# A change to a kernel

A Trainium2 kernel in Tile for eight cores. Each change is traced through the code before it is run; then its result is given, and at the end why.

## The inputs

From the reference program:

~~~python
D_MODEL = 1024
BATCH = 1
SEQ = 512
DEPTH = 2
GRID_W = 64
CTX_LEN = 256
Q_BLOCK = 128
ROPE_THETA = 10000.0
EPS = 1e-6
N_MOD = 6
N_BRANCH = 3
CONV_DIM = 512
CONV_WIDTH = 31
MLA_HEADS = 8
MLA_Q_RANK = 384
MLA_KV_RANK = 256
MLA_NOPE = 64
MLA_ROPE = 32
MLA_V = 64
MLA_QK = MLA_NOPE + MLA_ROPE
GQA_HEADS = 8
GQA_KV_HEADS = 2
GQA_HEAD_DIM = 64
GQA_GROUP = GQA_HEADS // GQA_KV_HEADS
D_FF = 2816
FFN_CONV_WIDTH = 3
MLA_SCALE = MLA_QK ** -0.5
GQA_SCALE = GQA_HEAD_DIM ** -0.5
SECTION_WIDTHS = (2 * CONV_DIM, MLA_Q_RANK, MLA_KV_RANK, MLA_ROPE,
                  GQA_HEADS * GQA_HEAD_DIM, GQA_KV_HEADS * GQA_HEAD_DIM, GQA_KV_HEADS * GQA_HEAD_DIM,
                  N_BRANCH * D_MODEL)
IN_COLS = 2 * CONV_DIM + MLA_Q_RANK + MLA_KV_RANK + MLA_ROPE + (GQA_HEADS + 2 * GQA_KV_HEADS) * GQA_HEAD_DIM + N_BRANCH * D_MODEL
kernel_name = 'hybrid_conv_mla_gqa_dit_trunk'
~~~

The reference program's inputs, by name, type and shape, before any split over the cores:

~~~text
x: bfloat16 [1, 512, 1024]
c: bfloat16 [1, 1024]
ctx: bfloat16 [1, 256, 1024]
c_ctx: bfloat16 [1024]
w_mod: bfloat16 [2, 1024, 6144]
b_mod: bfloat16 [2, 6144]
g_norm1: bfloat16 [2, 1024]
g_norm2: bfloat16 [2, 1024]
w_in: bfloat16 [2, 1024, 5536]
b_gate: bfloat16 [2, 3072]
conv_dw_w: bfloat16 [2, 31, 512]
conv_dw_b: bfloat16 [2, 512]
conv_ln_g: bfloat16 [2, 512]
conv_ln_b: bfloat16 [2, 512]
w_conv_out: bfloat16 [2, 512, 1024]
g_q_a: bfloat16 [2, 384]
w_q_b: bfloat16 [2, 384, 768]
g_kv_a: bfloat16 [2, 256]
w_kv_b: bfloat16 [2, 256, 1024]
g_mla_q: bfloat16 [2, 96]
g_mla_k: bfloat16 [2, 96]
w_mla_o: bfloat16 [2, 512, 1024]
g_gqa_q: bfloat16 [2, 64]
g_gqa_k: bfloat16 [2, 64]
w_gqa_o: bfloat16 [2, 512, 1024]
w_out: bfloat16 [2, 1024, 1024]
w_up: bfloat16 [2, 1024, 5632]
ffn_dw_w: bfloat16 [2, 3, 5632]
ffn_dw_b: bfloat16 [2, 5632]
w_down: bfloat16 [2, 2816, 1024]
~~~

## The kernel

This version passes the check below. Parts that the changes do not touch are left out, as marked.

~~~python
import ml_dtypes
import numpy as np
import concourse.bass as bass
from concourse import mybir
AF = mybir.ActivationFunctionType
ALU = mybir.AluOpType
AX = mybir.AxisListType
BF = mybir.dt.bfloat16
F32 = mybir.dt.float32
F16 = mybir.dt.float16
FR = mybir.dt.float32r
EIGHT = ("core_a", "core_b", "hbm")
EPS = 1e-6
FB = (128, 128, 96)
def input_shard_spec():
    last3 = (None, None, EIGHT)
    last2 = (None, EIGHT)
    return {
        "x": last3, "ctx": last3,
        "g_norm1": last2, "g_norm2": last2,
        "conv_dw_w": last3, "conv_dw_b": last2, "conv_ln_g": last2, "conv_ln_b": last2,
        "w_conv_out": last3,
        "w_mla_o": last3, "w_gqa_o": last3, "w_out": last3,
        "w_down": (None, EIGHT, None),
    }
def rope_tables(rot, rows, cols):
    nf = rot // 4
    inv = 1.0 / (10000.0 ** (np.arange(nf, dtype=np.float32) / nf))
    ar, ac = rows[:, None] * inv, cols[:, None] * inv
    ang = np.concatenate([ar, ar, ac, ac], axis=-1)
    return np.cos(ang).T, np.sin(ang).T
def build_consts():
    eye = np.eye(128, dtype=np.float32)
    sel = np.zeros((128, 2), np.float32)
    sel[0:64, 0] = 1.0
    sel[64:128, 1] = 1.0
    rows = np.repeat(np.arange(8), 64).astype(np.float32)
    cols = np.tile(np.arange(64), 8).astype(np.float32)
    own = np.zeros((8, 96, 192), np.float32)
    own[:, :32, 0:32] = 1.0
    own[:, :32, 64:128] = 1.0
    for rot, c0 in ((32, 0), (64, 64)):
        c, s = (a.T for a in rope_tables(rot, rows, cols))
        s = s.reshape(512, 2, 2, rot // 4) * np.array([-1.0, 1.0], np.float32)[None, None, :, None]
        for h in range(2):
            own[:, 32 + 32 * h:64 + 32 * h, c0:c0 + rot] = c.reshape(2, 8, 32, rot)[h]
            own[:, 32 + 32 * h:64 + 32 * h, c0 + rot:c0 + 2 * rot] = s.reshape(2, 8, 32, rot)[h]
    return (np.concatenate([eye, sel], 1).astype(ml_dtypes.bfloat16), eye, own)
class Stream:
    def __init__(self, i):
        self.i, self.name = i, "cab"[i]
        self.cond = 1 if i == 0 else 0
        self.sl = slice(256 * i, 256 * i + 256)
class Wide:
    def __init__(self, name, a, e):
        self.name, self.n, self.sl = name, e - a, slice(a, e)
        self.o = 0 if name == "c" else 2
        self.nb, self.nh = self.n // 128, self.n // 2
def kernel(tc, ins, outs):
    from contextlib import ExitStack
    with ExitStack() as es:
        K(tc, ins, outs, es).run()
class K:
    def __init__(self, tc, ins, outs, es):
        self.tc, self.nc, self.ins, self.outs = tc, tc.nc, ins, outs
        self.const = es.enter_context(tc.sbuf_pool(name="const", bufs=1))
        self.wp = es.enter_context(tc.sbuf_pool(name="wts", bufs=1))
        self.ex = es.enter_context(tc.sbuf_pool(name="exch", bufs=1))
        self.wk = es.enter_context(tc.sbuf_pool(name="work", bufs=1))
        self.wk2 = es.enter_context(tc.sbuf_pool(name="work2", bufs=2))
        self.wkb = es.enter_context(tc.sbuf_pool(name="workb", bufs=14))
        self.wkf = es.enter_context(tc.sbuf_pool(name="workf", bufs=8))
        self.pb = es.enter_context(tc.psum_pool(name="pbig", bufs=8))
        self.S = [Stream(i) for i in range(3)]
        self.C, self.X = Wide("c", 0, 256), Wide("x", 256, 768)
        self.es = es
        self.nsem = 0
        self.dsts = {}
        self.view = {}
    def big(self, dtype=F32):
        return self.pb.tile([128, 512], F32, name="big", tag="big")
    def small(self, dtype=F32, cols=512):
        return self.pb.tile([128, cols], dtype, name="sml", tag="big")
    def dst(self, name, shape, dtype=F16):
        if name not in self.dsts:
            self.dsts[name] = self.ex.tile(shape, dtype, name=name)
        return self.dsts[name]
    def gather(self, out, in_, pat, rearr=False, sizes=None):
        cc = self.cc
        sem = cc.sems[self.nsem]
        self.nsem += 1
        kw = {"rearrange": pat, "sizes": sizes} if rearr else {"repeat": pat}
        inc = cc.remote_dma_broadcast_einops(out, in_, remote_sem=sem, **kw)
        cc.wait_inc(sem, inc, acquire=[out])
    def rsq(self, out, ssq, scale, n, P=128):
        nc = self.nc
        v = self.wk2.tile([128, 32], F32, name="rsqv")
        nc.vector.tensor_scalar(v[0:P, 0:n], ssq, scale, EPS, ALU.mult, ALU.add)
        nc.gpsimd.tensor_tensor(out, v[0:P, 0:n], self.nhalf[0:P, 0:n], ALU.pow)
    def setup(self):
        nc, ins, const = self.nc, self.ins, self.const
        self.pid = nc.sync.partition_id()
        c1n, eyen, ownn = build_consts()
        d1, de, self.do = (nc.inline_tensor(a, name=n) for a, n in ((c1n, "kc1"), (eyen, "kce"), (ownn, "kco")))
        self.wrm = const.tile([128, 512], BF, name="wrm")
        nc.gpsimd.memset(self.wrm[:], 0.0)
        self.ones32 = const.tile([128, 1], F32, name="ones32")
        nc.vector.memset(self.ones32[:], 1.0)
        self.nhalf = const.tile([128, 32], F32, name="nhalf")
        nc.vector.memset(self.nhalf[:], -0.5)
        self.ones = const.tile([128, 1], BF, name="ones")
        nc.vector.memset(self.ones[:], 1.0)
        thw = const.tile([128, 1], F32, name="thw")
        nc.scalar.activation(thw[:], self.ones32[:], AF.Tanh)
        self.c1 = const.tile([128, 130], BF, name="c1")
        nc.sync.dma_start(out=self.c1[:], in_=d1[:, :])
        self.ident = self.c1[:, 0:128]
        self.selb = self.c1[:, 128:130]
        s1 = const.tile([16, 128], BF, name="s1")
        s1b = const.tile([16, 128], BF, name="s1b")
        xin = self.wk.tile([128, 6, 128], BF, name="xin")
        nc.scalar.dma_start(out=xin[:, 0:2, :], in_=ins["ctx"][0].rearrange("(b p) c -> p b c", p=128))
        nc.scalar.dma_start(out=xin[:, 2:6, :], in_=ins["x"][0].rearrange("(b p) c -> p b c", p=128))
        nc.scalar.dma_start(out=s1[0:8, :], in_=ins["c"][0, :].rearrange("(k p) -> k p", p=128))
        nc.scalar.dma_start(out=s1[8:16, :], in_=ins["c_ctx"][:].rearrange("(k p) -> k p", p=128))
        nc.scalar.dma_start(out=s1b[12:14, :], in_=ins["g_norm1"][:, :])
        nc.scalar.dma_start(out=s1b[14:16, :], in_=ins["g_norm2"][:, :])
        self.wmod = {}
        self.load_wmod0(0, 2, "w_dn")
        nc.sync.dma_start(out=s1b[0:6, :], in_=ins["b_mod"][0, :].rearrange("(j c) -> j c", j=6)[:, bass.ds(self.pid * 128, 128)])
        nc.sync.dma_start(out=s1b[6:12, :], in_=ins["b_mod"][1, bass.ds(self.pid * 768, 768)].rearrange("(k p) -> k p", p=128))
        self.W = {}
        self.setup0()
        self.p1 = const.tile([128, 16], F32, name="p1")
        self.xT = const.tile([128, 768], F32, name="xT")
        px = self.small(BF, 1024)
        for b in range(6):
            nc.tensor.transpose(px[:, b * 128:b * 128 + 128], xin[:, b, :], self.ident)
        sq = self.wkb.tile([128, 512], BF, name="sq", tag="wb")
        sqc = self.wkb.tile([128, 512], BF, name="sq", tag="wb")
        pt = self.small(BF, 1024)
        nc.tensor.transpose(pt[:, 0:16], s1[:, :], self.ident[0:16, 0:16])
        nc.scalar.activation(sqc[:, 0:256], px[:, 0:256], AF.Square)
        nc.scalar.activation(sq[:], px[:, 256:768], AF.Square)
        pc = const.tile([128, 16], F32, name="pcond")
        nc.vector.tensor_copy(pc[:], pt[:, 0:16])
        pc = pc[:]
        th = const.tile([128, 16], F32, name="thc")
        nc.scalar.activation(th[:], pc, AF.Tanh, scale=0.5)
        self.stats("st", [(sqc, 2), (sq, 4)])
        sc = const.tile([128, 16], F32, name="scf")
        nc.vector.scalar_tensor_tensor(sc[:], th[:], 1.0, pc, ALU.add, ALU.mult)
        self.sc = const.tile([128, 8, 2, 2], BF, name="sc")
        scv = sc[:].rearrange("p (s k) -> p k s", s=2)
        nc.vector.tensor_scalar(scv, scv, 0.5, None, ALU.mult)
        nc.vector.tensor_copy(self.sc[:, :, 0, :], scv)
        nc.vector.tensor_tensor(self.sc[:, :, 1, :], scv, self.sc[:, :, 0, :], ALU.subtract)
        nc.vector.tensor_copy(self.xT[:, 0:256], px[:, 0:256])
        nc.vector.tensor_copy(self.xT[:, 256:768], px[:, 256:768])
        pt = self.small(BF, 1024)
        nc.tensor.transpose(pt[:, 0:16], s1b[:, :], self.ident[0:16, 0:16])
        nc.scalar.copy(self.p1[:], pt[:, 0:16])
    def warm(self, n):
        ps = self.big()
        r = self.wrm
        for _ in range(n):
            self.nc.tensor.matmul(ps[:, 0:512], r[:, 0:128], r[:], start=True, stop=True)
    def idents(self):
        nc, const = self.nc, self.const
        self.identr = const.tile([128, 128], FR, name="identr")
        nc.vector.tensor_copy(self.identr[:], self.ident)
        self.identh = const.tile([128, 128], F16, name="identh")
        nc.vector.tensor_copy(self.identh[:], self.ident)
    def idents2(self):
        nc, const = self.nc, self.const
        self.sel = const.tile([128, 2], F16, name="sel")
        nc.vector.tensor_copy(self.sel[:], self.c1[:, 128:130])
        self.identf = const.tile([128, 128], F32, name="identf")
        nc.vector.tensor_copy(self.identf[:], self.ident)
        self.negid = const.tile([128, 128], BF, name="negid")
        nc.gpsimd.tensor_scalar(self.negid[:], self.ident, -1.0, None, ALU.mult)
        for br, P in (("m", 97), ("g", 65)):
            nc.scalar.copy(self.dsts["qk" + br][P - 1:P, 1, :], self.ones32[P - 1:P, :].to_broadcast([1, 768]))
    def load_wmod0(self, b0, b1, tag):
        t = self.wp.tile([128, b1 - b0, 8, 128], BF, name=f"w_mod0{b0}", tag=tag)
        if b0:
            self.hold(t)
        src = self.ins["w_mod"][0].rearrange("(k p) (j c) -> p j k c", p=128, j=6)
        for j in range(b0, b1):
            self.wmod[j] = t[:, j - b0]
            self.nc.sync.dma_start(out=t[:, j - b0], in_=src[:, j, :, bass.ds(self.pid * 128, 128)])
    def load_wmod(self):
        w = self.wmod_1 = self.wp.tile([128, 8, 768], BF, name="w_mod", tag="modup")
        self.hold(w)
        src = self.ins["w_mod"][1].rearrange("(k p) c -> p k c", p=128)
        for k in range(0, 8, 2):
            self.nc.sync.dma_start(out=w[:, k:k + 2, :], in_=src[:, k:k + 2, bass.ds(self.pid * 768, 768)])
    def hold(self, tile):
        ap = tile[:]
        while len(ap.shape) > 2:
            ap = ap[:, 0]
        self.nc.gpsimd.memset(ap[0:1, 0:1], 0.0)
    def param_loads(self):
        nc, ins, const, pid = self.nc, self.ins, self.const, self.pid
        ld = nc.sync.dma_start
        self.s2 = s2 = const.tile([80, 128], BF, name="s2")
        nc.gpsimd.memset(s2[:], 0.0)
        self.s2a = const.tile([10, 128], BF, name="s2a")
        self.s3 = s3 = const.tile([32, 128], BF, name="s3")
        nc.gpsimd.memset(s3[:], 0.0)
        self.gr = gr = const.tile([1, 2, 320], BF, name="grow")
        self.own = const.tile([96, 192], F32, name="own")
        yield
        ld(out=self.own[:], in_=self.do[bass.ds(pid, 1), :, :].rearrange("a p c -> (a p) c"))
        for nm, c0, w in (("g_mla_q", 0, 96), ("g_mla_k", 96, 96), ("g_gqa_q", 192, 64), ("g_gqa_k", 256, 64)):
            yield ld(out=gr[:, :, c0:c0 + w], in_=ins[nm][:, :].unsqueeze(0))
        yield ld(out=self.s2a[0:6, :], in_=ins["g_q_a"][:, :].rearrange("l (b c) -> (l b) c", c=128))
        yield ld(out=self.s2a[6:10, :], in_=ins["g_kv_a"][:, :].rearrange("l (b c) -> (l b) c", c=128))
        for l in range(2):
            yield ld(out=s3[16 * l:16 * l + 15, :], in_=ins["conv_dw_w"][l, 0:30, :].rearrange("(p q) c -> p (q c)", q=2))
            yield ld(out=s3[16 * l + 15:16 * l + 16, 0:64], in_=ins["conv_dw_w"][l, 30:31, :])
        for i, nm in enumerate(("conv_dw_b", "conv_ln_g", "conv_ln_b")):
            yield ld(out=s2[6 + 2 * i:8 + 2 * i, 0:64], in_=ins[nm][:, :])
        yield ld(out=s2[0:6, :], in_=ins["b_gate"][:, :].rearrange("l (b c) -> (l b) c", b=3)[:, bass.ds(pid * 128, 128)])
        for i in range(3):
            off = bass.ds(pid * 352 + 128 * i, FB[i])
            yield ld(out=s2[22 + 12 * i:34 + 12 * i, 0:FB[i]], in_=ins["ffn_dw_w"][:, :, :].rearrange("l t (h c) -> (l t h) c", h=2)[:, off])
            yield ld(out=s2[58 + 4 * i:62 + 4 * i, 0:FB[i]], in_=ins["ffn_dw_b"][:, :].rearrange("l (h c) -> (l h) c", h=2)[:, off])
    def setup2(self):
        nc, const = self.nc, self.const
        pt = self.small(BF, 1024)
        nc.tensor.transpose(pt[:, 0:80], self.s2[:, :], self.ident[0:80, 0:80])
        nc.tensor.transpose(pt[:, 80:112], self.s3[:, :], self.ident[0:32, 0:32])
        self.p2 = const.tile([128, 112], F32, name="p2")
        self.p2h = const.tile([128, 112], F32, name="p2h")
        nc.scalar.copy(self.p2[:], pt[:, 0:112])
        nc.scalar.copy(self.p2[64:128, 6:12], pt[0:64, 6:12])
        nc.gpsimd.tensor_scalar(self.p2h[:], self.p2[:], 0.5, None, ALU.mult)
    def setup1(self):
        nc, const = self.nc, self.const
        pt = self.small(BF, 1024)
        nc.tensor.transpose(pt[:, 0:10], self.s2a[:, :], self.ident[0:10, 0:10])
        self.p2a = const.tile([128, 10], F32, name="p2a")
        nc.scalar.copy(self.p2a[:], pt[:, 0:10])
        self.gb = const.tile([96, 2, 320], F32, name="gb")
        on = const.tile([1, 96], BF, name="onerow")
        nc.gpsimd.memset(on[:], 1.0)
        for l in range(2):
            pg = self.small()
            nc.tensor.matmul(pg[0:96, 0:320], on[:], self.gr[:, l, :], start=True, stop=True)
            nc.scalar.copy(self.gb[:, l, :], pg[0:96, 0:320])
    def setup0(self):
        nc, const = self.nc, self.const
        for br in "mg":
            nc.gpsimd.memset(self.dsts["v" + br][:], 1.0)
        self.y2 = {}
        for S in (self.C, self.X):
            y = const.tile([128, S.n + 32], F16, name="y2" + S.name)
            nc.gpsimd.memset(y[:], 0.0)
            self.y2[S.name] = y
    def P(self, l, nm, i=0, half=False, P=128):
        c = {"bg": 3 * l + i, "dwb": 6 + l, "lng": 8 + l, "lnb": 10 + l, "fw": 22 + i + 6 * l, "fb": 58 + i + 2 * l}[nm]
        t = self.p2h if half else self.p2
        return t[0:P, c:c + 1]
    def mod_tiles(self, l):
        if l not in self.mod:
            self.mod[l] = (self.const.tile([128, 6, 2], F32, name=f"mod{l}"), self.const.tile([128, 2, 2], F32, name=f"modA{l}"),
                           self.const.tile([128, 2], F32, name=f"g1h{l}"))
        return self.mod[l]
    def mod_derive(self, l, b0, b1):
        nc = self.nc
        m, A, g1h = self.mod[l]
        for i, (j, g) in enumerate(((1, 12), (4, 14))):
            if b0 <= j < b1:
                nc.vector.tensor_scalar(A[:, i, :], m[:, j, :], 1.0, self.p1[:, g + l:g + l + 1], ALU.add, ALU.mult)
        if b1 > 2:
            nc.vector.tensor_scalar(g1h[:], m[:, 2, :], 0.5, None, ALU.mult)
    def mods0(self, b0, b1):
        nc = self.nc
        ps = self.small()
        for b in range(b0, b1):
            for k in range(8):
                nc.tensor.matmul(ps[:, 4 * b:4 * b + 4], self.wmod[b][:, k, :], self.sc[:, k].rearrange("p a s -> p (a s)"), start=(k == 0 and b == b0), stop=(k == 7 and b == b1 - 1))
        m, A, g1h = self.mod_tiles(0)
        pv = ps[:, 0:24].rearrange("p (b a s) -> p b a s", a=2, s=2)
        mb = m[:, b0:b1]
        nc.vector.tensor_tensor(mb, pv[:, b0:b1, 0, :], self.p1[:, b0:b1].unsqueeze(2).to_broadcast([128, b1 - b0, 2]), ALU.add)
        nc.vector.tensor_tensor(mb, pv[:, b0:b1, 1, :], mb, ALU.add)
        self.mod_derive(0, b0, b1)
    def mods(self):
        nc = self.nc
        w = self.wmod_1
        ps = self.small()
        for k in range(8):
            for b in range(6):
                nc.tensor.matmul(ps[:, 4 * b:4 * b + 4], w[:, k, 128 * b:128 * b + 128], self.sc[:, k].rearrange("p a s -> p (a s)"), start=(k == 0 and b == 0), stop=(k == 7 and b == 5))
        pay = self.wk.tile([128, 6, 2], F32, name="modpay")
        pv = ps[:, 0:24].rearrange("p (b a s) -> p b a s", a=2, s=2)
        nc.vector.tensor_tensor(pay[:], pv[:, :, 0, :], self.p1[:, 6:12].unsqueeze(2).to_broadcast([128, 6, 2]), ALU.add)
        nc.vector.tensor_tensor(pay[:], pv[:, :, 1, :], pay[:], ALU.add)
        self.gather(self.dsts["modall"][:], pay[:].rearrange("p b s -> p (b s)"), "R p f -> S p R f")
    def mods_own(self):
        nc = self.nc
        m, _, _ = self.mod_tiles(1)
        vpid = nc.vector.partition_id()
        view = self.dsts["modall"][:].rearrange("p r f -> p (r f)").rearrange("p (j r s) -> p j r s", r=8, s=2)
        nc.vector.tensor_copy(m[:].unsqueeze(2), view[:, :, bass.ds(vpid, 1), :])
        self.mod_derive(1, 0, 6)
    def wtile(self, name, shape, hold=True, tag=None):
        t = self.W[name] = self.wp.tile(shape, BF, name=name, tag=tag or name)
        if hold:
            self.hold(t)
        return t
    def win(self, l):
        return self.ins["w_in"][l].rearrange("(k p) c -> p k c", p=128)
    SECS = (("kva", 384, 288), ("qa", 0, 384), ("gk", 1184, 256), ("gq", 672, 512))
    def weights_a0(self, l=0, hold=False, secs=(0, 1)):
        if 0 in secs:
            self.wlat = {}
        for i in secs:
            nm, c0, w = self.SECS[i]
            t = self.wlat[nm] = self.wtile("w_" + nm, [128, 8, w], hold)
            for k in ((0, 4) if w < 512 else (0, 2, 4, 6)):
                e = k + (4 if w < 512 else 2)
                self.nc.sync.dma_start(out=t[:, k:e, :], in_=self.win(l)[:, k:e, 1024 + c0:1024 + c0 + w])
            if l == 0 and nm == "qa":
                for _ in range(7):
                    next(self.plg)
    def weights_a1(self, l, hold):
        nc, ins = self.nc, self.ins
        wkvb = self.wtile("w_kvb", [128, 2, 1024], hold)
        nc.sync.dma_start(out=wkvb[:], in_=ins["w_kv_b"][l].rearrange("(k p) c -> p k c", p=128))
        wqb = self.wtile("w_qb", [128, 3, 768], hold)
        nc.sync.dma_start(out=wqb[:], in_=ins["w_q_b"][l].rearrange("(k p) c -> p k c", p=128))
    def weights_b(self, l, hold):
        nc, pid = self.nc, self.pid
        glu = self.wtile("w_glu", [128, 8, 128], hold)
        for h in range(2):
            nc.sync.dma_start(out=glu[:, :, 64 * h:64 * h + 64], in_=self.win(l)[:, :, bass.ds(pid * 64 + 512 * h, 64)])
    def weights_c(self, l):
        nc, ins, pid = self.nc, self.ins, self.pid
# ... lines 342 to 352 left out
    def weights_d0(self, l):
        nc, ins = self.nc, self.ins
        dn = self.wtile("w_dn", [128, 3, 1024])
        for i in range(3):
            nc.sync.dma_start(out=dn[0:FB[i], i, :], in_=ins["w_down"][l, 128 * i:128 * i + FB[i], :])
    def weights_d(self, l):
        nc, ins, pid = self.nc, self.ins, self.pid
        up = self.wtile("w_up", [128, 8, 2, 352], True, "modup")
        src = ins["w_up"][l].rearrange("(k p) c -> p k c", p=128)
        for k in range(0, 8, 4):
            for h in range(2):
                nc.sync.dma_start(out=up[:, k:k + 4, h, :], in_=src[:, k:k + 4, bass.ds(pid * 352 + 2816 * h, 352)])
    def diags(self, l):
        diag = self.W["diag"] = self.wp.tile([128, 16, 64], BF, name="diag")
        for q in range(2):
            self.nc.vector.tensor_tensor(
                diag[64 * q:64 * q + 64],
                self.ident[64 * q:64 * q + 64, 64 * q:64 * q + 64].unsqueeze(1).to_broadcast([64, 16, 64]),
                self.p2h[64 * q:64 * q + 64, 80 + 16 * l:96 + 16 * l].unsqueeze(2).to_broadcast([64, 16, 64]), ALU.mult)
    def square(self, sl, eng):
        sq = self.wkb.tile([128, 512], BF, name="sq", tag="wb")
        n = sl.stop - sl.start
        xs = self.xT[:, sl]
        if eng == "act":
            self.nc.scalar.activation(sq[:, 0:n], xs, AF.Square)
        else:
            self.nc.vector.tensor_tensor(sq[:, 0:n], xs, xs, ALU.mult)
        return sq
    def stats(self, name, sqs):
        nc = self.nc
        nb = sum(b for _, b in sqs)
        ps = self.small()
        c = 0
        for sq, k in sqs:
            for b in range(k):
                nc.tensor.matmul(ps[:, c:c + 1], sq[:, 128 * b:128 * b + 128], self.ones[:], start=True, stop=True)
                c += 1
        pay = self.wk2.tile([128, 8], F32, name="stpay")
        nc.vector.tensor_copy(pay[:, 0:nb], ps[:, 0:nb])
        self.gather(self.dsts[name][:], pay[:, 0:nb], "R p f -> S p R f")
    def norm_r(self, name, nb):
        nc = self.nc
        ssq = self.wk2.tile([128, 8], F32, name="ssq")
        nc.vector.tensor_reduce(ssq[:, 0:nb], self.dsts[name][:].rearrange("p r b -> p b r"), AX.X, ALU.add)
        v = self.wk2.tile([128, 8], F32, name="rsv")
        nc.vector.tensor_scalar(v[:, 0:nb], ssq[:, 0:nb], 1.0 / 1024, EPS, ALU.mult, ALU.add)
        rb = self.wk2.tile([128, 8], FR, name="rbn", bufs=3)
        nc.gpsimd.tensor_tensor(rb[:, 0:nb], v[:, 0:nb], self.nhalf[:, 0:nb], ALU.pow)
        return rb
    def norm_bc(self, rb, b0):
        nc = self.nc
        bc = self.big()
        for b in range(2):
            nc.tensor.matmul(bc[:, 128 * b:128 * b + 128], rb[:, b0 + b:b0 + b + 1].to_broadcast([128, 128]), self.identr[:], start=True, stop=True)
        return bc
    def norm1(self, l, S, bc):
        nc = self.nc
        m, A, _ = self.mod[l]
        t = self.wkf.tile([128, 512], F32, name="nt", tag="wf")
        nc.vector.scalar_tensor_tensor(t[:, 0:256], self.xT[:, S.sl], A[:, 0, S.cond:S.cond + 1], bc[:, 0:256], ALU.mult, ALU.mult)
        bias = m[:, 0, S.cond:S.cond + 1]
        hv = self.hpay[:, :, :, 32 * S.i:32 * S.i + 32]
        tv = t[:, 0:256].rearrange("p (s c) -> p s c", s=8)
        nc.scalar.activation(hv[:, :, 0, :], tv, AF.Identity, bias=bias)
        return lambda: nc.vector.scalar_tensor_tensor(hv[:, :, 1, :], tv, bias, hv[:, :, 0, :], ALU.add, ALU.subtract)
    def send_h1(self, l, mid=None):
        self.gather(self.dsts["ht"][:], self.hpay[:], "R p S i c -> S p R i c", True)
        if mid:
            mid()
        for i in range(l, 3):
            self.gather(self.dsts["e1"][:, :, 256 * i:256 * i + 256], self.hpay[:, :, 0, 32 * i:32 * i + 32], "R p a c -> S p R (a c)")
    def norm2(self, l, S, bc):
        nc = self.nc
        t = self.wkf.tile([128, 512], F32, name="nt", tag="wf")
        m, A, _ = self.mod[l]
        nc.vector.scalar_tensor_tensor(t[:, 0:256], self.xT[:, S.sl], A[:, 1, S.cond:S.cond + 1], bc[:, 0:256], ALU.mult, ALU.mult)
        h = self.wk.tile([128, 256], F16, name="hown" + S.name)
        nc.scalar.activation(h[:], t[:, 0:256], AF.Identity, bias=m[:, 3, S.cond:S.cond + 1])
        self.gather(self.dsts["e2"][:, :, S.sl], h[:], "R p c -> S p R c")
    def rope_gains(self, l):
        nc = self.nc
        self.tab = {}
        for nm, g0, nope, rot, c0 in (("mq", 0, 64, 32, 0), ("mk", 96, 64, 32, 0), ("gq", 192, 0, 64, 64), ("gk", 256, 0, 64, 64)):
            d = nope + rot
            g = self.gb[:, l, g0:g0 + d]
            C = self.wk.tile([96, d], F32, name="tc" + nm)
# ... lines 439 to 441 left out
            Sn = self.wk.tile([96, rot], F32, name="ts" + nm)
# ... lines 443 to 445 left out
            for h in range(2):
                nc.gpsimd.tensor_tensor(sv[:, :, h, :], ov[:, :, h, :], gv[:, :, 1 - h, :], ALU.mult)
            self.tab[nm] = (C, Sn)
    def rope(self, out, src, nm, nh, nope, tab=None):
        nc = self.nc
        C, Sn = tab or self.tab[nm]
        d = C.shape[1]
        rot = d - nope
        nc.vector.tensor_tensor(out, src, C[:, :].unsqueeze(1).to_broadcast([96, nh, d]), ALU.mult)
        sw = self.wkf.tile([96, 512], F32, name="sw", tag="wf")
# ... lines 456 to 462 left out
    def qkv(self, l):
        nc, W = self.nc, self.W
        ht = self.dsts["ht"]
        T = 96
        def sec(nm):
            w = self.wlat[nm]
            wd = w.shape[2]
            ps = self.big()
            for k in range(8):
                for i in range(2):
                    nc.tensor.matmul(ps[0:T, 0:wd], ht[:, k, i, :], w[:, k, :], start=(k == 0 and i == 0), stop=(k == 7 and i == 1))
            return ps
        ms = self.wk.tile([T, 32], F32, name="ms")
        rs = self.wk.tile([T, 32], F32, name="rs")
        ep = self.wk.tile([T, 32], F32, name="ep")
        new = lambda nm, dt=F32, w=512: self.wkf.tile([T, w], dt, name=nm, tag="wf")
        def rsqrt(a, b):
            nc.vector.tensor_scalar(ep[:, a:b], ms[:, a:b], EPS, None, ALU.add)
            nc.gpsimd.tensor_tensor(rs[:, a:b], ep[:, a:b], self.nhalf[0:T, a:b], ALU.pow)
        def bc(ap, h, d):
            return ap.unsqueeze(2).to_broadcast([T, h, d])
        def tr(src, h, d, ps, c):
            nc.tensor.matmul(ps[0:d, c * T:c * T + T], src[:, h, :], self.identr[0:T, 0:T], start=True, stop=True)
        heads = lambda ap, d: ap.rearrange("p (h d) -> p h d", d=d)
        pkva = sec("kva")
# ... lines 488 to 495 left out
        la = self.wk.tile([T, 640], F32, name="latn")
        nc.scalar.activation(la[:, 0:384], pqa[0:T, 0:384], AF.Identity, scale=rs[:, 0:1])
        nc.vector.tensor_scalar(la[:, 384:640], pkva[0:T, 0:256], rs[:, 1:2], None, ALU.mult)
        kr = self.wk.tile([T, 32], F32, name="krt")
# ... lines 500 to 502 left out
        vp = self.wk.tile([T, 8, 64], F16, name="vpay", tag="vpay", bufs=2)
# ... lines 504 to 506 left out
        nc.vector.tensor_reduce(ms[:, 28:30], heads(sq[:, 0:128], 64), AX.X, ALU.add)
        self.gather(self.dsts["vg"][:, :, 0:64], vp[:], "R (b p) S c -> S (R p) b c", True, dict(p=16))
        tk = self.wk.tile([T, 2, 64], F32, name="tgk")
        self.rope(tk[:], heads(pgk[0:T, 0:128], 64), "gk", 2, 0)
# ... lines 511 to 516 left out
        l32 = self.wk.tile([128, 5, T], F32, name="l32")
        lh = self.wk.tile([128, 2, 5, T], F16, name="lath")
# ... lines 519 to 542 left out
        trk = self.wk.tile([T, 2, 64], FR, name="trgk")
# ... lines 544 to 551 left out
        vp = self.wk.tile([T, 8, 64], F16, name="vpay", tag="vpay", bufs=2)
        for b in range(2):
            nc.scalar.copy(vp[:, 4 * b:4 * b + 4, :], pk[b][:, :, 64:128])
        self.gather(self.dsts["vm"][:, :, 0:64], vp[:], "R (b p) S c -> S (R p) b c", True, dict(p=16))
        for c, s_ in sqs:
            nc.vector.tensor_reduce(ms[:, c:c + 4], s_, AX.X, ALU.add)
        yield "up"
        gp = self.wk.tile([64, 8, 2, T], FR, name="gpay", tag="xp", bufs=2)
        ps = self.big()
        for h in range(2):
            tr(trk, h, 64, ps, h)
        nc.scalar.copy(gp[:, :, 1, :].rearrange("p (a g) c -> p a g c", a=2), ps[0:64, 0:2 * T].rearrange("p (a c) -> p a c", a=2).unsqueeze(2).to_broadcast([64, 2, 4, T]))
        for b in range(2):
            ps = self.big()
            for h in range(4):
                tr(trq, 4 * b + h, 64, ps, h)
            nc.scalar.copy(gp[:, 4 * b:4 * b + 4, 0, :], ps[0:64, 0:4 * T].rearrange("p (h c) -> p h c", h=4))
        self.gather(self.dsts["qkg"][0:64], gp[:], "R d S s (b p) -> S d s (b R p)", True, dict(p=16))
        tk = []
        for b in range(2):
            t = heads(new("tmk")[:, 0:256], 64)
            nc.vector.tensor_tensor(t, pk[b][:, :, 0:64], Ck[:, 0:64].unsqueeze(1).to_broadcast([T, 4, 64]), ALU.mult)
            tk.append(t)
        for b in range(2):
            s_ = heads(new("sqmq")[:, 0:384], 96)
            nc.scalar.activation(s_, pq[b], AF.Square, scale=96 ** -0.5)
            nc.vector.tensor_reduce(ms[:, 4 + 4 * b:8 + 4 * b], s_, AX.X, ALU.add)
        nc.vector.tensor_scalar(ms[:, 12:20], ms[:, 12:20], ms[:, 2:3], None, ALU.add)
        rsqrt(4, 20)
        yield "gqa"
        tm = []
        for b in range(2):
            t = heads(new("tmq")[:, 0:384], 96)
            self.rope(t, pq[b], "mq", 4, 64)
            tm.append(t)
        trm, trm2 = [], []
        for b in range(2):
            o = heads(new("trmk", FR)[:, 0:384], 96)
            r = rs[:, 12 + 4 * b:16 + 4 * b]
            nc.vector.tensor_tensor(o[:, :, 0:64], tk[b], bc(r, 4, 64), ALU.mult)
            nc.vector.tensor_tensor(o[:, :, 64:96], kr[:].unsqueeze(1).to_broadcast([T, 4, 32]), bc(r, 4, 32), ALU.mult)
            trm2.append(o)
        for b in range(2):
            o = heads(new("trmq", FR)[:, 0:384], 96)
            nc.vector.tensor_tensor(o, tm[b], bc(rs[:, 4 + 4 * b:8 + 4 * b], 4, 96), ALU.mult)
            trm.append(o)
        yield "mla"
        mp = self.wk.tile([96, 8, 2, T], FR, name="mlapay", tag="xp", bufs=2)
        for i, src in ((1, trm2), (0, trm)):
            for b in range(2):
                ps = self.big()
                for h in range(4):
                    tr(src[b], h, 96, ps, h)
                dst, sv = mp[:, 4 * b:4 * b + 4, i, :], ps[0:96, 0:4 * T].rearrange("p (h c) -> p h c", h=4)
                if b:
                    nc.vector.tensor_copy(dst, sv)
                else:
                    nc.scalar.copy(dst, sv)
        self.gather(self.dsts["qkm"][0:96], mp[:], "R d S s (b p) -> S d s (b R p)", True, dict(p=16))
    def att_max(self, S, br):
        nc = self.nc
        P = 96 if br == "m" else 64
        qk = self.dsts["qk" + br]
        q0 = S.sl.start
        parts = ((0, 256),) if S.cond else ((0, 384), (384, 768))
        mx = self.wk2.tile([128, 2, 2], F32, name="mx")
        nm = self.wk2.tile([128, 2], BF, name="nm", bufs=4)
        for b in range(2):
            for j, (a, e) in enumerate(parts):
                ps = self.big()
                nc.tensor.matmul(ps[:, 0:e - a], qk[0:P, 0, q0 + 128 * b:q0 + 128 * b + 128], qk[0:P, 1, a:e], start=True, stop=True)
                nc.vector.reduce_max(nm[:, b:b + 1] if S.cond else mx[:, b, j:j + 1], ps[:, 0:e - a], axis=AX.X)
        if not S.cond:
            nc.vector.tensor_reduce(nm[:], mx[:], AX.X, ALU.max)
        return nm
    def att_row(self, S, br, nm):
        nc = self.nc
        P = 96 if br == "m" else 64
        pm = self.small()
        for b in range(2):
            nc.tensor.matmul(pm[P:P + 1, 128 * b:128 * b + 128], nm[:, b:b + 1], self.negid[:], start=True, stop=True, tile_position=(0, P))
        nc.scalar.copy(self.dsts["qk" + br][P:P + 1, 0, S.sl], pm[P:P + 1, 0:256])
    def att_main(self, S, br):
        nc = self.nc
        scale = 96 ** -0.5 if br == "m" else 64 ** -0.5
        qk, va = self.dsts["qk" + br], self.dsts["v" + br]
        nch = 2 if S.cond else 6
        po = self.big()
        pts = []
        def pv(b):
            for q in range(2):
                nc.tensor.matmul(po[:, 65 * q:65 * q + 65], pts[b][:, 128 * q:128 * q + 128], va[:, b, 0:65], start=(b == 0 and q == 0), stop=(b == nch - 1 and q == 1))
        for b in range(nch):
            ps = self.big()
            nc.tensor.matmul(ps[:, 0:256], qk[:, 1, 128 * b:128 * b + 128], qk[:, 0, S.sl], start=True, stop=True)
            p = self.wkb.tile([128, 512], BF, name="p", tag="wb")
            nc.scalar.activation(p[:, 0:256], ps[:, 0:256], AF.Exp, scale=scale)
            pts.append(p)
            if b >= 2:
                pv(b - 2)
        for b in range(max(0, nch - 2), nch):
            pv(b)
        return po
    def att_norm(self, po):
        nc = self.nc
        ov = po[:, 0:130].rearrange("p (q d) -> p q d", d=65)
        rc = self.wk2.tile([128, 2, 1], F32, name="rc")
        nc.vector.reciprocal(rc[:], ov[:, :, 64:65])
        o = self.wk2.tile([128, 2, 64], F16, name="onorm", bufs=3)
        nc.vector.tensor_tensor(o[:], ov[:, :, 0:64], rc[:].to_broadcast([128, 2, 64]), ALU.mult)
        return o
    def att_out(self, S, br, o, opay):
        nc = self.nc
        o0 = 0 if br == "m" else 64
        pt = self.small(F16, 1024)
        for q in range(2):
            nc.tensor.transpose(pt[o0:o0 + 64, 128 * q:128 * q + 128], o[:, q, :], self.identh[:])
        nc.scalar.copy(opay[o0:o0 + 64, :].rearrange("p (r b t) -> p b r t", r=8, t=16),
                       pt[o0:o0 + 64, 0:256].rearrange("p (b r t) -> p b r t", r=8, t=16))
    def proj(self, ps, w, c0, M, h, n):
        for k in range(8):
            self.nc.tensor.matmul(ps[0:M, 0:n], w[:, k, c0:c0 + M], h[:, k, :], start=(k == 0), stop=(k == 7))
    def conv_glu(self, l, S):
        nc, W = self.nc, self.W
        n, nh = S.n, S.nh
        ps = self.big()
        self.proj(ps, W["w_glu"], 0, 128, self.dsts["e1"][:, :, S.sl], n)
        th = self.wkb.tile([64, 512], F16, name="gth", tag="wb")
        nc.scalar.activation(th[:, 0:n], ps[64:128, 0:n], AF.Tanh, scale=0.5)
        y = self.y2[S.name]
        nc.vector.scalar_tensor_tensor(y[0:64, 15:15 + n], th[:, 0:n], 1.0, ps[0:64, 0:n], ALU.add, ALU.mult)
        nc.vector.tensor_copy(y[64:128, 14:14 + n], y[0:64, 15:15 + n])
    def conv_taps(self, l, S):
        nc, W = self.nc, self.W
        n, nh = S.n, S.nh
        y = self.y2[S.name]
        pc = self.big()
        for t in range(16):
            for hf in range(2):
                nc.tensor.matmul(pc[64 * hf:64 * hf + 64, 0:nh], W["diag"][:, t, :], y[:, 2 * t + nh * hf:2 * t + nh * hf + nh], start=(t == 0), stop=(t == 15))
        yb = self.wk.tile([128, nh], F16, name="yb" + S.name)
        sq = self.wk2.tile([128, 256], BF, name="ysq")
        nc.scalar.activation(yb[:], pc[:, 0:nh], AF.Identity, bias=self.P(l, "dwb"))
        nc.scalar.activation(sq[:, 0:nh], pc[:, 0:nh], AF.Square, bias=self.P(l, "dwb"))
        st = self.small()
        hb = nh // 128
        for i, (t, sel) in enumerate(((yb, self.sel), (sq, self.selb))):
            for b in range(hb):
                c = i * S.nb + 2 * b
                nc.tensor.matmul(st[:, c:c + 2], t[:, 128 * b:128 * b + 128], sel, start=True, stop=True)
        nc.vector.tensor_copy(self.lnpay[:, :, S.o:S.o + S.nb], st[:, 0:2 * S.nb].rearrange("p (i b) -> p i b", i=2))
        if S.o:
            self.gather(self.dsts["ln"][:], self.lnpay[:].rearrange("p i b -> p (i b)"), "R p f -> S p R f")
        return yb
    def conv_r(self):
        nc = self.nc
        s = self.wk2.tile([128, 2, 6], F32, name="lns")
        nc.vector.tensor_reduce(s[:].rearrange("p i b -> p (i b)"), self.dsts["ln"][:].rearrange("p r b -> p b r"), AX.X, ALU.add)
        d = nc.vector
        v = self.wk2.tile([128, 4, 6], F32, name="lnv4")
        mu, mq, va, r = (v[:, k] for k in range(4))
        d.tensor_scalar(s[:], s[:], 1.0 / 512, None, ALU.mult)
        d.tensor_tensor(mq, s[:, 0], s[:, 0], ALU.mult)
        d.tensor_tensor(va, s[:, 1], mq, ALU.subtract)
        d.tensor_scalar(va, va, 0.0, EPS, ALU.max, ALU.add)
        nc.gpsimd.tensor_tensor(r, va, self.nhalf[:, 0:6], ALU.pow)
        rb = self.wk2.tile([128, 2, 6], F16, name="lnrb")
        d.tensor_copy(rb[:, 0], r)
        d.scalar_tensor_tensor(rb[:, 1], r, -1.0, s[:, 0], ALU.mult, ALU.mult)
        return rb
    def conv_b(self, l, S, yb, rb):
        nc = self.nc
        n, nh, nb = S.n, S.nh, S.nb
        hb = nh // 128
        bc = self.big()
        for i in range(2):
            for hf in range(2):
                for b in range(hb):
                    c = S.o + 2 * b + hf
                    nc.tensor.matmul(bc[64 * hf:64 * hf + 64, i * nh + 128 * b:i * nh + 128 * b + 128], rb[:, i, c:c + 1].to_broadcast([128, 64]), self.identh, start=True, stop=True)
        t = self.wkf.tile([128, 512], F32, name="lnt", tag="wf")
        nc.vector.tensor_tensor(t[:, 0:nh], yb[:], bc[:, 0:nh], ALU.mult)
        nc.vector.tensor_tensor(t[:, 0:nh], t[:, 0:nh], bc[:, nh:2 * nh], ALU.add)
        v = self.wkf.tile([128, 512], F32, name="lnv", tag="wf")
        nc.vector.tensor_scalar(v[:, 0:nh], t[:, 0:nh], self.P(l, "lng", half=True), self.P(l, "lnb", half=True), ALU.mult, ALU.add)
        th = self.wkf.tile([128, 512], F32, name="lnth", tag="wf")
        nc.scalar.activation(th[:, 0:nh], v[:, 0:nh], AF.Tanh)
        ypay = self.wk.tile([128, nh], F16, name="ypay" + S.name)
        nc.vector.scalar_tensor_tensor(ypay[:], th[:, 0:nh], 1.0, v[:, 0:nh], ALU.add, ALU.mult)
        ya = self.dst("y" + S.name, [128, 8, nh])
        self.gather(ya[:], ypay[:], "R p c -> S p R c")
    def gate_tile(self, S):
        return self.wk.tile([128, 3, S.n], F16, name="gate" + S.name, tag="gate" + S.name)
    def gates(self, l, S, T, blocks=(0, 1, 2)):
        nc = self.nc
        n = S.n
        for b in blocks:
            ps = self.big()
            self.proj(ps, self.W["w_gate"], 128 * b, 128, self.dsts["e1"][:, :, S.sl], n)
            nc.scalar.activation(T[:, b, :], ps[:, 0:n], AF.Tanh, scale=0.5, bias=self.P(l, "bg", b, True))
    def merge_a(self, l, S, T):
        nc, W = self.nc, self.W
# ... lines 754 to 760 left out
        u = self.wk.tile([128, n], F16, name="mu0" + S.name)
# ... lines 762 to 764 left out
    def merge(self, l, S, T, u0):
        nc, W = self.nc, self.W
        oa = self.dsts["e2"]
        u = [self.wkb.tile([128, 512], F16, name=f"mu{i}", tag="wb") for i in range(2)]
# ... lines 769 to 776 left out
        mp = self.wk2.tile([128, 256], F16, name="mpay")
        nc.vector.tensor_tensor(mp[:], u[0][:, 0:256], u[1][:, 0:256], ALU.add)
        self.gather(self.dsts["e1"][:, :, S.sl], mp[:], "R p c -> S p R c")
    def outproj(self, l, S):
        nc = self.nc
        ps = self.big()
        self.proj(ps, self.W["w_out"], 0, 128, self.dsts["e1"][:, :, S.sl], 256)
        xt = self.xT[:, S.sl]
        nc.vector.scalar_tensor_tensor(xt, ps[:, 0:256], self.mod[l][2][:, S.cond:S.cond + 1], xt, ALU.mult, ALU.add)
    def ffn_up(self, l, S):
        nc, up = self.nc, self.W["w_up"]
        h = self.dsts["e2"]
        a, e = {0: (0, 256), 1: (256, 513), 2: (511, 768)}[S.i]
        n, o = e - a, S.sl.start - a
        lo, hi = 1 - o, min(256, n - o - 1)
        F = self.wk2.tile([128, 3, 256], F16, name="F", bufs=3)
        for i, M in enumerate(FB):
            pss, cs = [], []
            for hf in (1, 0):
                ps = self.big()
                for k in range(8):
                    nc.tensor.matmul(ps[0:M, 0:n], up[:, k, hf, 128 * i:128 * i + M], h[:, k, a:e], start=(k == 0), stop=(k == 7))
                half = hf == 1
                w = [self.P(l, "fw", 12 * i + 2 * t + hf, half, M) for t in range(3)]
                c = self.wkf.tile([128, 256], F32, name=f"cv{hf}", tag="wf")
# ... lines 802 to 811 left out
    def ffn_gate(self):
        nc = self.nc
        if self.pend is None:
            return
        F, i, M, (g, a) = self.pend
        self.pend = None
        th = self.wkb.tile([128, 512], F16, name="fth", tag="wb")
        nc.scalar.activation(th[0:M, 0:256], g[0:M, :], AF.Tanh)
        nc.vector.scalar_tensor_tensor(g[0:M, :], th[0:M, 0:256], 1.0, g[0:M, :], ALU.add, ALU.mult)
        nc.gpsimd.tensor_tensor(F[0:M, i, :], g[0:M, :], a[0:M, :], ALU.mult)
    def ffn_down(self, l, S, F):
        nc, dn = self.nc, self.W["w_dn"]
        rp = self.wk.tile([128, 8, 256], F16, name="rspay", tag="xp", bufs=2)
        for j in range(0, 8, 2):
# ... lines 826 to 832 left out
            else:
                nc.scalar.copy(rp[:, j:j + 2, :], sv)
        self.gather(self.dsts["e1"][:, :, S.sl], rp[:], "R p S c -> S p R c", True)
    def ffn_res(self, l, S):
        nc = self.nc
        ra = self.dsts["e1"]
        ps = self.big()
        for k in range(8):
            nc.tensor.matmul(ps[:, 0:256], self.identh[:], ra[:, k, S.sl], start=(k == 0), stop=(k == 7))
        xt = self.xT[:, S.sl]
        nc.vector.scalar_tensor_tensor(xt, ps[:, 0:256], self.mod[l][0][:, 5, S.cond:S.cond + 1], xt, ALU.mult, ALU.add)
    def declare(self):
# ... lines 845 to 853 left out
        for S in self.S:
            self.dst("st" + S.name, [128, 8, 2], F32)
        for W in (self.C, self.X):
            self.dst("y" + W.name, [128, 8, W.nh])
        self.hpay = self.wk.tile([128, 8, 2, 96], F16, name="hpay")
        self.dst("ln", [128, 8, 12], F32)
        self.lnpay = self.wk.tile([128, 2, 6], F32, name="lnpay")
        self.mod = {}
        self.pend = None
    def run(self):
        tc, nc = self.tc, self.nc
        self.declare()
        with tc.collective(replica_groups=[list(range(8))], shared_outs=[t[:] for t in self.dsts.values()], sems=56) as cc:
            self.cc = cc
            ms = tc.manual_schedule()
            ms.__enter__()
            self.setup()
            for l in range(2):
                self.layer(l)
            flat = self.dsts["e2"].bitcast(BF)[:].rearrange("p r c -> p (r c)") if False else self.dsts["e2"][:].rearrange("p r c -> p (r c)").bitcast(BF)
            oas = []
            for S in self.S[1:]:
                self.ffn_res(1, S)
                xb = self.wkb.tile([128, 512], BF, name="xb", tag="wb")
                nc.scalar.copy(xb[:, 0:256], self.xT[:, S.sl])
                pt = self.small(BF, 1024)
                for b in range(2):
                    nc.tensor.transpose(pt[:, 128 * b:128 * b + 128], xb[:, 128 * b:128 * b + 128], self.ident)
                op = self.wk2.tile([128, 2, 128], BF, name="op")
                nc.vector.tensor_copy(op[:], pt[:, 0:256].rearrange("p (b c) -> p b c", c=128))
                oa = flat[:, 2048 * (S.i - 1):2048 * S.i].rearrange("p (b c) -> p b c", b=2)
                self.gather(oa, op[:], "R p b c -> S p b (R c)")
                oas.append(oa)
            ms.__exit__(None, None, None)
        ov = self.outs[0][0].rearrange("(h b p) c -> h p b c", h=2, p=128)
        for h, oa in enumerate(oas):
            (nc.sync, nc.scalar)[h].dma_start(out=ov[h], in_=oa)
    def until(self, gen, mark):
        for m in gen:
            if m == mark:
                break
    def layer(self, l):
        C, X = self.C, self.X
        c, a, b = self.S
        SS = self.S[l:]
        if l == 0:
            self.plg = self.param_loads()
            next(self.plg)
            self.idents()
            self.weights_a0(0, True)
            self.mods0(0, 2)
            rb = self.norm_r("st", 6)
            bcs = [self.norm_bc(rb, 2 * i) for i in range(3)]
            los = [self.norm1(0, S, bcs[S.i]) for S in SS]
            for lo in los:
                lo()
            self.warm(11)
            self.send_h1(0, lambda: self.weights_a0(0, True, (2, 3)))
            self.idents2()
            self.weights_a1(0, True)
            for _ in self.plg:
                pass
            self.weights_b(0, True)
        else:
            rb, los = {}, {}
            def res(S):
                self.ffn_res(0, S)
                return self.square(S.sl, "act")
            def bc(S):
                return self.norm_bc(self.norm_r("st" + S.name, 2), 0)
            sc = res(c)
            sa = res(a)
            self.stats("stc", [(sc, 2)])
            self.stats("sta", [(sa, 2)])
            sb = res(b)
            lo = [self.norm1(1, c, bc(c))]
            self.stats("stb", [(sb, 2)])
            lo.append(self.norm1(1, a, bc(a)))
            lo[0]()
            lo[1]()
            self.norm1(1, b, bc(b))()
            self.warm(5)
            self.send_h1(1)
        self.weights_c(l)
        if l == 0:
            self.load_wmod0(2, 5, "w_dn")
            self.load_wmod0(5, 6, "mod05")
            self.load_wmod()
        q = self.qkv(l)
        self.until(q, "kva")
        if l == 0:
            self.setup1()
        self.rope_gains(l)
        if l:
            self.diags(l)
        T = {W.name: self.gate_tile(W) for W in ((C, X) if l == 0 else (X,))}
        yb, u = {}, {}
        self.until(q, "lat")
        if l == 0:
            self.setup2()
            self.diags(l)
            self.conv_glu(l, C)
            self.until(q, "up")
            self.conv_glu(l, X)
            yb["c"] = self.conv_taps(l, C)
            self.mods0(2, 6)
            self.until(q, "gqa")
            yb["x"] = self.conv_taps(l, X)
            self.until(q, "mla")
            self.gates(l, X, T["x"], (0, 1))
            self.until(q, None)
        else:
            self.gates(l, X, T["x"], (0,))
            self.until(q, "up")
            self.conv_glu(l, X)
            self.until(q, "gqa")
            yb["x"] = self.conv_taps(l, X)
            self.until(q, "mla")
            self.gates(l, X, T["x"], (1,))
            self.until(q, None)
        self.weights_d0(l)
        op = {S.i: self.wk.tile([128, 256], F16, name="opay" + S.name) for S in SS}
        nm, po = {}, {}
        for S in SS:
            nm[S.i] = self.att_max(S, "g")
            if S is SS[0]:
                rc = self.conv_r()
        for S in SS:
            self.att_row(S, "g", nm[S.i])
        self.gates(l, X, T["x"], (2,))
        for W in ((C, X) if l == 0 else (X,)):
            self.conv_b(l, W, yb[W.name], rc)
        if l == 0:
            self.mods()
            self.gates(l, C, T["c"])
            self.mods_own()
        self.weights_d(l)
        for S in SS:
            po[S.i] = self.att_main(S, "g")
            nm[S.i] = self.att_max(S, "m")
        on = {S.i: self.att_norm(po[S.i]) for S in SS}
        for S in SS:
            self.att_row(S, "m", nm[S.i])
        for S in SS:
            self.att_out(S, "g", on[S.i], op[S.i])
        def main(S):
            return self.att_norm(self.att_main(S, "m"))
        def out(S, o):
            self.att_out(S, "m", o, op[S.i])
            self.gather(self.dsts["e2"][:, :, S.sl], op[S.i][:], "R p c -> S p R c")
        def merge(S):
            W = C if S.cond else X
            x0 = S.sl.start - W.sl.start
            self.merge(l, S, T[W.name][:, :, x0:x0 + 256], u[W.name][:, x0:x0 + 256])
        def outp(S):
            self.outproj(l, S)
            return self.square(S.sl, "act")
        def stat(S, sq):
            self.stats("st" + S.name, [(sq, 2)])
        def norm2(S):
            self.norm2(l, S, self.norm_bc(self.norm_r("st" + S.name, 2), 0))
        F = {}
        if l == 0:
            oc = main(c)
            oa = main(a)
            out(c, oc)
            ob = main(b)
            out(a, oa)
            u["c"] = self.merge_a(l, C, T["c"])
            out(b, ob)
            merge(c)
            u["x"] = self.merge_a(l, X, T["x"])
            merge(a)
            merge(b)
            sc = outp(c)
            sa = outp(a)
            stat(c, sc)
            stat(a, sa)
            sb = outp(b)
            norm2(c)
            stat(b, sb)
            norm2(a)
            norm2(b)
            self.warm(4)
            self.weights_a0(1, True, (0, 1, 2, 3))
            self.weights_a1(1, True)
            self.weights_b(1, True)
            F[0] = self.ffn_up(l, c)
            F[1] = self.ffn_up(l, a)
            self.ffn_down(l, c, F[0])
            F[2] = self.ffn_up(l, b)
            self.ffn_down(l, a, F[1])
            self.ffn_gate()
            self.ffn_down(l, b, F[2])
        else:
            oa = main(a)
            ob = main(b)
            out(a, oa)
            u["x"] = self.merge_a(l, X, T["x"])
            out(b, ob)
            merge(a)
            merge(b)
# ... lines 1056 to 1068 left out
~~~

## The check

Each version is built for the chip and then run in the instruction-level simulator with its race detector on. The run must end, and the outputs must be finite and agree with the reference within bounds. A version can fail by a data race, a semaphore race, a deadlock, NaN or inf, wrong values, a read of memory that it has not written, or a refusal by the build. The simulator fills memory that was never written with NaN and refuses most reads of bytes that still belong to an earlier tile. Tile gives a tile its slot at its first write; tiles of one tag take their slots in the order in which the code first writes them, while other ready work may be reordered; a deadlock over slots is found when the kernel is built.

## Change 1, to the kernel above

~~~diff
--- before.py
+++ after.py
@@ -102,7 +102,7 @@
         self.pid = nc.sync.partition_id()
         c1n, eyen, ownn = build_consts()
         d1, de, self.do = (nc.inline_tensor(a, name=n) for a, n in ((c1n, "kc1"), (eyen, "kce"), (ownn, "kco")))
-        self.wrm = const.tile([128, 512], BF, name="wrm")
+        self.wrm = const.tile([128, 256], BF, name="wrm")
         nc.gpsimd.memset(self.wrm[:], 0.0)
         self.ones32 = const.tile([128, 1], F32, name="ones32")
         nc.vector.memset(self.ones32[:], 1.0)
@@ -164,7 +164,8 @@
         ps = self.big()
         r = self.wrm
         for _ in range(n):
-            self.nc.tensor.matmul(ps[:, 0:512], r[:, 0:128], r[:], start=True, stop=True)
+            for c in (0, 256):
+                self.nc.tensor.matmul(ps[:, c:c + 256], r[:, 0:128], r[:], start=True, stop=True)
     def idents(self):
         nc, const = self.nc, self.const
         self.identr = const.tile([128, 128], FR, name="identr")
@@ -615,7 +616,7 @@
         q0 = S.sl.start
         parts = ((0, 256),) if S.cond else ((0, 384), (384, 768))
         mx = self.wk2.tile([128, 2, 2], F32, name="mx")
-        nm = self.wk2.tile([128, 2], BF, name="nm", bufs=4)
+        nm = self.wk2.tile([128, 2], BF, name="nm", bufs=6)
         for b in range(2):
             for j, (a, e) in enumerate(parts):
                 ps = self.big()
@@ -910,10 +911,10 @@
             self.warm(11)
             self.send_h1(0, lambda: self.weights_a0(0, True, (2, 3)))
             self.idents2()
+            self.weights_b(0, True)
             self.weights_a1(0, True)
             for _ in self.plg:
                 pass
-            self.weights_b(0, True)
         else:
             rb, los = {}, {}
             def res(S):
@@ -950,18 +951,18 @@
         yb, u = {}, {}
         self.until(q, "lat")
         if l == 0:
+            self.conv_glu(l, C)
+            self.until(q, "up")
             self.setup2()
             self.diags(l)
-            self.conv_glu(l, C)
-            self.until(q, "up")
             self.conv_glu(l, X)
             yb["c"] = self.conv_taps(l, C)
-            self.mods0(2, 6)
             self.until(q, "gqa")
             yb["x"] = self.conv_taps(l, X)
             self.until(q, "mla")
             self.gates(l, X, T["x"], (0, 1))
             self.until(q, None)
+            self.mods0(2, 6)
         else:
             self.gates(l, X, T["x"], (0,))
             self.until(q, "up")
@@ -976,24 +977,25 @@
         nm, po = {}, {}
         for S in SS:
             nm[S.i] = self.att_max(S, "g")
-            if S is SS[0]:
-                rc = self.conv_r()
+        rc = self.conv_r()
+        self.gates(l, X, T["x"], (2,))
         for S in SS:
             self.att_row(S, "g", nm[S.i])
-        self.gates(l, X, T["x"], (2,))
+        if l == 0:
+            self.gates(l, C, T["c"])
+        for S in SS:
+            nm[S.i] = self.att_max(S, "m")
         for W in ((C, X) if l == 0 else (X,)):
             self.conv_b(l, W, yb[W.name], rc)
         if l == 0:
             self.mods()
-            self.gates(l, C, T["c"])
             self.mods_own()
+        for S in SS:
+            self.att_row(S, "m", nm[S.i])
         self.weights_d(l)
         for S in SS:
             po[S.i] = self.att_main(S, "g")
-            nm[S.i] = self.att_max(S, "m")
         on = {S.i: self.att_norm(po[S.i]) for S in SS}
-        for S in SS:
-            self.att_row(S, "m", nm[S.i])
         for S in SS:
             self.att_out(S, "g", on[S.i], op[S.i])
         def main(S):
~~~

### Trace

1. Hunks in order.
   - `wrm` shrinks from 512 to 256 BF columns.
   - `warm` writes one bank as two 256-column halves.
   - `nm` goes from 4 to 6 slots in `work2`.
   - `weights_b(0, True)` moves before `weights_a1` and the remaining `plg` loads.
   - Layer 0: `conv_glu(C)` and `until "up"` move before `setup2`/`diags`; `mods0(2, 6)` moves after `until(q, None)`.
   - Attention: `conv_r` follows all g maxima; gate block 2 precedes the g rows; gates C precede the m maxima; m maxima and m rows move ahead of `att_main(S, "g")`.

2. `warm`: for c=0 the output is `ps[:, 0:256]`, moving `r[:]` is [128, 256], stationary `r[:, 0:128]`. For c=256 the output is `ps[:, 256:512]`. Each is 1 KiB inside one 2 KiB bank. Does the second `start=True` spoil the first? It clears written bits only, and no later matmul accumulates there. Nothing reads `ps`. `memset(self.wrm[:], 0.0)` covers all 256 columns. The printed lines show no other user of `wrm`.

3. Space: `wrm` gives back 512 bytes per partition. Two more `nm` slots of 4 bytes, even padded, cost less.

4. `nm` lifetime, layer 0: three g tiles are written, three `att_row(S, "g", nm[S.i])` read them, then the m loop overwrites the dictionary entries with three new tiles. Could a g row take an m maximum? The g loop ends before the m assignments, so no. Six tiles fit six slots; layer 1 has two plus two. `mx` has two slots, each released by its own `tensor_reduce` inside `att_max`.

5. `weights_b` early: tag `w_glu` is its own, the hold is a first write, and both halves of the DMA fill 64 columns each. Do param loads come late for a reader? `for _ in self.plg` still finishes before `qkv` starts, and `setup2` is later. `setup1` reads `s2a` and `gr`, also loaded earlier in program order.

6. `conv_glu(l, C)` before `setup2`: it uses `w_glu`, `e1`, `gth` and `y2`, with no `self.P`. `conv_taps` needs `p2` through `self.P(l, "dwb")` and `W["diag"]`; both calls still follow `setup2` and `diags`. The gates use `p2h` and come later. Does the qkv part between "lat" and "up" use `p2`? Printed lines there show none; part of qkv is left out, and no verdict rests on it.

7. PSUM slots: `pk` is read after "up" for `tmk`, and `pq` until `self.rope(t, pq[b], "mq", 4, 64)`, so up to four banks stay held. Between "up" and "gqa" the additions are `setup2` 1, glu 1, taps 2, each drained by a following copy, activation or `scalar_tensor_tensor`. Four held plus two or so stays below eight. `mods0` leaves this window, which lowers pressure.

8. `mods0(2, 6)` later: weights are in `w_dn` (blocks 2–4) and `mod05`. `weights_d0(l)` reuses `w_dn` and comes immediately after, so the hold waits on matmuls already written in the code; no cycle. Who reads `mod[0]` blocks 2–5 before? `outproj` reads g1h, `norm2` reads block 3 and A[:, 1], `ffn_res` block 5: all later. `norm1` used blocks 0 and 1 from `mods0(0, 2)`.

9. `conv_r` later: `ln` was gathered in `conv_taps(l, X)`, with `lnpay` columns 0:2 from C and 2:6 from X written before. `rc` exists before `conv_b`. The next remote write to `ln` is in layer 1, after y gathers that depend on this read on every core.

10. Moved m maxima read `qkm[0:96]`, gathered at the end of `qkv`. `att_row` m writes partition 96, half 0, read only by `att_main` m later; half 1 row 96 holds the ones from `idents2`. The gather writes 0:96, so the row is not overwritten.

11. Peers overwriting `e1`: gates C read `e1[:, :, 0:256]` earlier than before. A peer's `merge(c)` gather needs this core's `e2` block c, whose transposes follow those gate matmuls on PE, and MATMULs complete in program order per the Trainium skill's TensorE page. That read is closed.

12. Semaphores: `self.nsem` advances per gather. Moved pieces `mods0`, `att_max`, `att_row`, `gates`, `conv_r`, `setup2` contain no gather, so the order ln, vm, qkg, qkm, y, modall relative to each other is kept and the count is unchanged.

13. `mods()` then `mods_own()` adjacent: Vector waits for `modall` from peers, whose payload needs only their own earlier Vector work. `weights_d` takes `modup` after `mods` read it. No circular wait.

14. `att_main` g: three `po` banks held plus two or three score banks, at most about six; `att_norm` releases them. Removing the interleaved maxima lowers the peak.

15. No fault emerged. The riskiest access is the early m row with the m maxima, closed by separate rows of `qkm` and by the order of the `nm` loops. The forecast is that the version should pass.

Verdict before the run: it passes the check (chance of passing: 91 in 100).

### Result

The version passed the check.

## Why change 1 passed

A near version deadlocked:

~~~text
concourse.bass_interp.DeadlockException: Deadlock detected!
Tile w_dn_817 (needed by I-818, InstMemset from kernel.py::203) is waiting for a slot of tag 'w_dn' (without tag= or offset=, a tile's tag is its name) of pool 'wts' (bufs=1); all of that tag's slots are held by w_mod02_380.
Tile big_957 (needed by I-958, InstMatmult from kernel.py::623) is waiting for a slot of tag 'big' (without tag= or offset=, a tile's tag is its name) of pool 'pbig' (bufs=8); all of that tag's slots are held by big_928, big_931, big_936, big_939, big_942, big_945, big_951, big_954.
If the tiles on a line above must be live at the same time, raise bufs= for their tag or give some of them another tag.
[cut]
~~~

From that version to this one:

~~~diff
--- before.py
+++ after.py
@@ -963,4 +963,5 @@
             self.gates(l, X, T["x"], (0, 1))
             self.until(q, None)
+            self.mods0(2, 6)
         else:
             self.gates(l, X, T["x"], (0,))
@@ -988,5 +989,4 @@
             self.conv_b(l, W, yb[W.name], rc)
         if l == 0:
-            self.mods0(2, 6)
             self.mods()
             self.mods_own()
~~~

The riskiest place is the tag `w_dn` in `wts` (bufs=1). In layer 0, `self.load_wmod0(2, 5, "w_dn")` puts modulation blocks 2 to 4 in its only slot, and their readers are the matmuls of `mods0(2, 6)`. `weights_d0` then asks for the same slot, and its first write is the Pool memset in `hold`. Here `self.mods0(2, 6)` stands directly after `self.until(q, None)`, before `self.weights_d0(l)`, so the release needs only work already written.

The near version had that call after the `conv_b` loop. Its message shows `w_dn_817` waiting in `InstMemset` for `w_mod02_380`, and `big_957`, at a matmul of `att_max`, waiting with all eight `big` slots held. The likely chain: the stuck memset stops later Pool work, including the `pow` in `conv_r`; Vector waits for that result, so its later `reduce_max` calls do not free score banks; PE stalls before it reaches `mods0`. The message gives the two waits, not the links between them.

The deciding rule comes from the message and Tile's slot behaviour: with one slot and the engine order fixed by `tc.manual_schedule()`, the old tile's last reader must be reachable without passing work queued behind the new tile's first write.

On a chip. No chip run of this version is shown, and a pass in the simulator leaves that open.

The trace in hindsight. The forecast was right. Step 8 decided it: it names `w_dn` and `mod05`, places `weights_d0` after the call, and finds that "the hold waits on matmuls already written in the code".

Step 12 is false in "the order ln, vm, qkg, qkm, y, modall": `ln` is sent by `conv_taps(l, X)` after `until(q, "gqa")`, so the order is vm, qkg, ln, qkm, y, modall. The moved calls it lists still contain no gather.

Step 15 named the early m row as riskiest; the near run points to step 8's slot. Step 7's "plus two or so" is an estimate, and its list of additions between "up" and "gqa" leaves out the three `big` tiles that `qkv` itself takes there for the `gp` payload. Step 13 is too narrow in "needs only their own earlier Vector work": the payload of `mods` also needs that core's own TensorE matmuls over `wmod_1`. They wait for no peer's `modall`, so its conclusion of no circular wait stands. Step 6 relied partly on left-out `qkv` lines; the pass settles that doubt and the bank count for the simulator.

To carry over. When the last reader of a tile in a bufs=1 tag is moved, check that it stays before the next tile's first write, here the Pool memset in `hold`. If it does not, and the engine's order is fixed as by `tc.manual_schedule()` here, follow what that stalled write blocks on its queue, up to the PSUM slots the reader needs.
